# A change to a kernel

A Trainium2 kernel in Tile for eight cores. Each change is traced through the code before it is run; then its result is given, and at the end why.

## The inputs

From the reference program:

~~~python
D_MODEL = 1024
BATCH = 1
SEQ = 2048
DEPTH = 1
POOL_WIDTH = D_MODEL
POOL_GROUPS = 4
POOL_GROUP_WIDTH = POOL_WIDTH // POOL_GROUPS
POOL_WINDOWS = (2, 4, 8, 16)
GLA_HEADS = 4
GLA_KEY_WIDTH = D_MODEL // 2
GLA_VALUE_WIDTH = D_MODEL
GLA_HEAD_K = GLA_KEY_WIDTH // GLA_HEADS
GLA_HEAD_V = GLA_VALUE_WIDTH // GLA_HEADS
GLA_GATE_RANK = 16
GLA_GATE_NORMALIZER = 16.0
GLA_CHUNK = 64
N_BRANCHES = 2
RMS_EPS = 1e-6
IN_SPLITS = (POOL_WIDTH, POOL_WIDTH, GLA_KEY_WIDTH, GLA_KEY_WIDTH, GLA_VALUE_WIDTH, GLA_VALUE_WIDTH, GLA_GATE_RANK, GLA_GATE_RANK, D_MODEL, D_MODEL)
IN_WIDTH = sum(IN_SPLITS)
kernel_name = "hybrid_pool_gla_gated_block"
_drawn_inputs = setup_float32
def setup_float32(seed: int = 0) -> dict:
    key = jax.random.key(0)
    ks = jax.random.split(key, 20)
    def nrm(k, shape, scale):
        return jax.random.normal(k, shape, jnp.float32) * scale
    L = DEPTH
    return {
        "x": nrm(ks[0], (BATCH, SEQ, D_MODEL), 1.0),
        "c": nrm(ks[1], (BATCH, D_MODEL), 1.0),
        "w_ada": nrm(ks[2], (L, D_MODEL, 3 * D_MODEL), 0.5 * D_MODEL ** -0.5),
        "b_ada": nrm(ks[3], (L, 3 * D_MODEL), 0.02),
        "g_pre": 1.0 + nrm(ks[4], (L, D_MODEL), 0.02),
        "g_post": 1.0 + nrm(ks[5], (L, D_MODEL), 0.02),
        "w_in": nrm(ks[6], (L, D_MODEL, IN_WIDTH), D_MODEL ** -0.5),
        "pool_w": nrm(ks[7], (L, POOL_GROUPS, POOL_GROUP_WIDTH, POOL_GROUP_WIDTH), POOL_GROUP_WIDTH ** -0.5),
        "pool_scale": 1.0 + nrm(ks[8], (L, POOL_WIDTH), 0.02),
        "gk_up_fwd": nrm(ks[9], (L, GLA_GATE_RANK, GLA_KEY_WIDTH), GLA_GATE_RANK ** -0.5),
        "gk_bias_fwd": nrm(ks[10], (L, GLA_KEY_WIDTH), 0.02),
        "gk_up_bwd": nrm(ks[11], (L, GLA_GATE_RANK, GLA_KEY_WIDTH), GLA_GATE_RANK ** -0.5),
        "gk_bias_bwd": nrm(ks[12], (L, GLA_KEY_WIDTH), 0.02),
        "gla_norm_g": 1.0 + nrm(ks[13], (L, GLA_HEAD_V), 0.02),
        "w_proj_pool": nrm(ks[14], (L, POOL_WIDTH, D_MODEL), POOL_WIDTH ** -0.5),
        "w_proj_gla": nrm(ks[15], (L, GLA_VALUE_WIDTH, D_MODEL), GLA_VALUE_WIDTH ** -0.5),
        "w_out": nrm(ks[16], (L, D_MODEL, D_MODEL), D_MODEL ** -0.5),
    }
def setup_float32(seed=0):
    import zlib
    import numpy as np
    out = dict(_drawn_inputs(seed))
    spreads = {}
    factors = {'g_pre': 5.643,
     'g_post': 22.443,
     'pool_scale': 26.478,
     'gk_bias_fwd': 64.0,
     'gk_bias_bwd': 64.0,
     'gla_norm_g': 64.0}
    for name, (base, spread) in spreads.items():
        noise = np.random.default_rng([zlib.crc32(name.encode()), seed]).standard_normal(out[name].shape)
        drawn = base * np.exp(spread * noise) if base else spread * noise
        out[name] = jnp.asarray(drawn.astype(out[name].dtype))
    for name, factor in factors.items():
        out[name] = (out[name] * factor).astype(out[name].dtype)
    return out
def setup_inputs():
    return {k: jnp.asarray(v).astype(jnp.bfloat16) for k, v in setup_float32(0).items()}
~~~

## The kernel

This version passes the check below.

~~~python
import numpy as np
import concourse.bass as bass
from concourse import mybir
from concourse.libnrt import ArmIdentity
from concourse.kernels.custom_comms.operand import get_peer_info
F32 = mybir.dt.float32
BF = mybir.dt.bfloat16
U8 = mybir.dt.uint8
ALU = mybir.AluOpType
AF = mybir.ActivationFunctionType
ET = mybir.EngineType
GROUPS = [list(range(8))]
D = 1024
KT = 8
T = 256
WINDOWS = (2, 4, 8, 16)
O_PIN, O_PG, O_Q, O_K, O_V, O_GG, O_LF, O_LB, O_BP, O_BG = 0, 1024, 2048, 2560, 3072, 4096, 5120, 5136, 5152, 6176
PIECES = ((0, 0, 128), (1, 0, 64), (1, 64, 64))
GROUPED = (((1, 2, 4), (3, 5), (6, 7)), ((1,), (4, 5), (2, 6), (3, 7)), ((1,), (4, 5), (2, 6), (3, 7)))
SEM_OF = tuple({q: 4 * i + j for j, qs in enumerate(g) for q in qs} for i, g in enumerate(GROUPED))
LO, HI, ALL = slice(0, 512), slice(512, 1024), slice(0, 1024)
def sent_columns(i, q):
    return (LO, HI) if i == 2 and q in (2, 3, 6, 7) else (ALL,)
HT_ORDER = (0, 1, 6, 4, 2, 3, 7, 5)
SYNC = mybir.DependencyInfo(mybir.DependencyClass.Sync, mybir.DependencyReason.DATA)
def input_shard_spec():
    eight = ("core_a", "core_b", "hbm")
    return {"x": (None, eight, None), "c": (None, eight), "w_ada": (None, eight, None)}
def _edge_tables():
    tab = np.zeros((8, 4 * 16 + 16), dtype=np.float32)
    for r in range(8):
        for g, w in enumerate(WINDOWS):
            for e in range(16):
                pos = r * T + (e if e < 8 else T - 16 + e)
                cnt = min(pos + w // 2, 8 * T) - max(pos - w // 2, 0)
                tab[r, g * 16 + e] = w / cnt
        if r > 0:
            tab[r, 64 + r - 1] = 1.0
        if r < 7:
            tab[r, 72 + r + 1] = 1.0
    return tab
def kernel(tc, ins, outs):
    nc = tc.nc
    PE, ACT, DVE, POOL, SP = nc.tensor, nc.scalar, nc.vector, nc.gpsimd, nc.sync
    out = outs[0][0] if len(outs[0].shape) == 3 else outs[0][:, :]
    x = ins["x"][0]
    w_in = ins["w_in"][0].rearrange("(k p) n -> p k n", p=128)
    edge_dram = nc.inline_tensor(_edge_tables(), name="edge_tab")
    from contextlib import ExitStack
    es = ExitStack()
    with es:
        const = es.enter_context(tc.sbuf_pool(name="const", bufs=1))
        wpool = es.enter_context(tc.sbuf_pool(name="wpool", bufs=9))
        work = es.enter_context(tc.sbuf_pool(name="work", bufs=1))
        tmp = es.enter_context(tc.sbuf_pool(name="tmp", bufs=2))
        psum = es.enter_context(tc.psum_pool(name="psum", bufs=1))
        es.enter_context(tc.manual_schedule())
        def mm_ps(shape, dt=F32, name="mm"):
            return psum.tile(shape, dt, tag="mm", bufs=6, name=name)
        def aux_ps(shape, dt=F32, name="aux"):
            return psum.tile(shape, dt, tag="aux", bufs=2, name=name)
        ACT.preload_act_table_set("natural_log_exp_and_others")
        xt = const.tile([128, 2, D], BF, name="xt")
        SP.dma_start(out=xt[:, 0, :], in_=x[0:128, :])
        stage_c = const.tile([1, 128], BF, name="stage_c")
        SP.dma_start(out=stage_c[:], in_=ins["c"][:, :])
        SP.dma_start(out=xt[:, 1, :], in_=x[128:256, :])
        wada = work.tile([128, 3 * D], BF, tag="wada", name="wada")
        bada = const.tile([24, 128], BF, name="bada")
        def load_ada(c):
            return SP.dma_start(out=wada[:, c * D:(c + 1) * D], in_=ins["w_ada"][0][:, c * D:(c + 1) * D])
        load_ada(0)
        SP.dma_start(out=bada[:], in_=ins["b_ada"][0].rearrange("(j p) -> j p", p=128))
        load_ada(1)
        stage = const.tile([18, 128], BF, name="stage")
        SP.dma_start(out=stage[0:8, :], in_=ins["g_pre"][0].rearrange("(r f) -> r f", f=128))
        ones = const.tile([128, 128], BF, name="ones")
        DVE.memset(ones[:], 1.0)
        warm = const.tile([128, 512], BF, name="warm")
        DVE.memset(warm[:], 0.5)
        ident = const.tile([128, 128], BF, name="ident")
        POOL.affine_select(ident[:], ones[:], pattern=[[-1, 128]], compare_op=ALU.is_equal, fill=0.0, base=0, channel_multiplier=1)
        eighth = const.tile([24, 24], BF, name="eighth")
        DVE.tensor_scalar_mul(eighth[:], ident[0:24, 0:24], 0.125)
        epsc = const.tile([128, 1], F32, name="epsc")
        DVE.memset(epsc[:], 1e-6)
        ss = const.tile([128, 5], F32, name="ss")
        rstd = const.tile([128, 3], F32, name="rstd")
        pair = const.tile([128, 128], F32, name="pair")
        pair_b = const.tile([128, 128], BF, name="pair_b")
        mean_w = const.tile([128, 128], BF, name="mean_w")
        DVE.memset(mean_w[:], 1.0 / 256.0)
        wlr = const.tile([128, KT, 32], BF, name="wlr")
        lr = const.tile([128, 2, 128], BF, name="lr")
        DVE.memset(lr[:], 1.0)
        lrT = const.tile([128, T], BF, name="lrT")
        gup = const.tile([128, 256], BF, name="gup")
        SP.dma_start(out=wlr[:], in_=w_in[:, :, O_LF:O_LF + 32])
        def load(key, c0, t=None):
            t = wpool.tile([128, KT, 256], BF, tag="w", name=f"{key}{c0}") if t is None else t
            return t, SP.dma_start(out=t[:] , in_=ins[key][0].rearrange("(k p) n -> p k n", p=128)[:, :, c0:c0 + 256])
        def loads(key, c0, n):
            return [load(key, c0 + 256 * i)[0] for i in range(n)]
        wk = loads("w_in", O_K, 1)
        def gate_weights(d, what, n, row):
            for i in range(2):
                r0 = 64 * i + 32 * d + row
                SP.dma_start(out=gup[r0:r0 + n, :], in_=what[:, 256 * i:256 * i + 256])
        def gate_bias(d):
            gate_weights(d, ins[("gk_bias_fwd", "gk_bias_bwd")[d]], 1, 16)
        gate_weights(0, ins["gk_up_fwd"][0], 16, 0)
        gate_weights(1, ins["gk_up_bwd"][0], 16, 0)
        gate_bias(0)
        wps = mm_ps([128, 512], name="wps")
        def spin(n, cols=512):
            for _ in range(n):
                PE.matmul(wps[:, 0:cols], lhsT=ones[:], rhs=warm[:, 0:cols], start=True, stop=True)
        xT = [mm_ps([128, 4, 128], name=f"xT{j}") for j in range(4)]
        xn = work.tile([128, KT, T], BF, tag="asT", name="xn")
        diag = const.tile([128, 2, 128], BF, name="diag")
        junk = work.tile([128, 512], BF, name="junk")
        junk2 = work.tile([128, D], BF, tag="y1", name="junk2")
        bias = const.tile([128, 2], F32, name="bias")
        def x_squares(m):
            ACT.activation(junk[:, 0:512], xt[:, m, 0:512], AF.Square, accum_out=ss[:, 2 * m:2 * m + 1])
            DVE.scalar_tensor_tensor(junk2[:, 0:512], xt[:, m, 512:1024], 1.0, xt[:, m, 512:1024], op0=ALU.mult, op1=ALU.mult, accum_out=ss[:, 2 * m + 1:2 * m + 2])
            DVE.tensor_scalar(bias[:, m:m + 1], ss[:, 2 * m + 1:2 * m + 2], 1.0 / D, 1e-6, op0=ALU.mult, op1=ALU.add)
        def x_stats(m):
            ACT.activation(rstd[:, m:m + 1], ss[:, 2 * m:2 * m + 1], AF.Ln, scale=1.0 / D, bias=bias[:, m:m + 1])
            ACT.activation(rstd[:, m:m + 1], rstd[:, m:m + 1], AF.Exp, scale=-0.5)
        def x_transpose(m):
            for k in range(KT):
                PE.matmul(xT[2 * m + k // 4][:, k % 4, :], lhsT=xt[:, m, k * 128:(k + 1) * 128], rhs=diag[:, m, :], start=True, stop=True)
        def x_evac(m, engs):
            for half, eng in enumerate(engs):
                dst, src = xn[:, 4 * half:4 * half + 4, m * 128:(m + 1) * 128], xT[2 * m + half][:]
                if eng is ACT:
                    ACT.copy(dst, src)
                else:
                    DVE.tensor_copy(dst, src)
        ada = const.tile([128, 8, 16], F32, name="ada")
        seg = work.tile([128, 16, 65], F32, tag="p1", name="seg")
        g16 = [work.tile([128, 2, 16, 65], F32, tag=f"g16{d}", name=f"g16{d}") for d in range(2)]
        la = [g[:, 0] for g in g16]
        cum = [g[:, 1] for g in g16]
        tri_f = tmp.tile([128, 4, 128], BF, tag="tm1", bufs=5, name="tri_f")
        tri = const.tile([128, 4, 128], U8, name="tri")
        with tc.collective(replica_groups=GROUPS, shared_outs=[ada[:]], sems=1) as cc:
            POOL.memset(seg[:], 1.0)
            POOL.memset(seg[:, :, 0:1], 0.0)
            POOL.memset(la[0][:, :, 64:65], 0.0)
            POOL.memset(la[1][:, :, 0:1], 0.0)
            POOL.memset(tri_f[:], 1.0)
            POOL.affine_select(tri_f[:], tri_f[:], pattern=[[0, 4], [1, 128]], compare_op=ALU.is_ge, fill=0.0, base=0, channel_multiplier=-1)
            POOL.tensor_copy(tri[:], tri_f[:])
            for c in range(2):
                POOL.tensor_add(pair_b[:, 64 * c:64 * c + 64], ident[:, 0:64], ident[:, 64:128])
                POOL.tensor_copy(pair[:, 64 * c:64 * c + 64], ident[:, 0:64])
                POOL.tensor_add(pair[:, 64 * c:64 * c + 64], pair[:, 64 * c:64 * c + 64], ident[:, 64:128])
            spin(4)
            cps = aux_ps([128, 1], name="cps")
            PE.matmul(cps[:], lhsT=stage_c[:], rhs=ones[0:1, 0:1], start=True, stop=True)
            spin(4)
            x_squares(0)
            ce = const.tile([128, 1], F32, name="ce")
            ACT.activation(ce[:], cps[:], AF.Exp, scale=-1.0)
            x_stats(0)
            DVE.tensor_scalar_add(ce[:], ce[:], 1.0)
            DVE.reciprocal(ce[:], ce[:])
            sc = const.tile([128, 1], BF, name="sc")
            DVE.tensor_mul(sc[:], ce[:], cps[:])
            x_squares(1)
            x_stats(1)
            adaps = mm_ps([128, 16], name="adaps")
            def ada_columns(ps, j0, n):
                PE.matmul(ps[:], lhsT=bada[:], rhs=eighth[:, j0:j0 + n], start=True, stop=False)
                for j in range(n):
                    PE.matmul(ps[:, j:j + 1], lhsT=wada[:, (j0 + j) * 128:(j0 + j + 1) * 128], rhs=sc[:], start=False, stop=(j == n - 1))
            cols = const.tile([128, 18], F32, name="cols")
            for m in range(2):
                DVE.tensor_scalar_mul(diag[:, m, :], ident[:], rstd[:, m:m + 1])
            stps = aux_ps([128, 8], BF, name="stps")
            PE.transpose(stps[:], stage[0:8, :], ident[0:8, 0:8])
            DVE.tensor_copy(cols[:, 0:8], stps[:])
            ada_columns(adaps, 0, 16)
            x_transpose(0)
            x_transpose(1)
            ada_mine = const.tile([128, 16], F32, name="ada_mine")
            DVE.tensor_copy(ada_mine[:, 0:8], adaps[:, 0:8])
            ada_ready = DVE.scalar_tensor_tensor(ada_mine[:, 8:16], adaps[:, 8:16], 0.125, cols[:, 0:8], op0=ALU.add, op1=ALU.mult)
            (recv,) = cc.sems
            inc = cc.remote_dma_broadcast_einops(ada[:], ada_mine[:], remote_sem=recv, repeat="R p f -> S p R f")
            cc.wait_inc(recv, inc, acquire=[ada[:]])
        x_evac(0, (ACT, ACT))
        x_evac(1, (DVE, ACT))
        spin(3)
        ada_sum = const.tile([128, 16], F32, name="ada_sum")
        DVE.tensor_reduce(ada_sum[:], ada[:].rearrange("p r c -> p c r"), axis=mybir.AxisListType.X, op=ALU.add)
        shift, gs = ada_sum[:, 0:8], ada_sum[:, 8:16]
        hT = [const.tile([128, T], BF, name=f"hT{k}") for k in range(KT)]
        spin(2)
        for k in HT_ORDER:
            if k in (6, 7):
                ACT.activation(hT[k][:], xn[:, k, :], AF.Identity, bias=shift[:, k:k + 1], scale=gs[:, k:k + 1])
            else:
                eng = POOL if k in (4, 5) else DVE
                eng.tensor_scalar(hT[k][:], xn[:, k, :], gs[:, k:k + 1], shift[:, k:k + 1], op0=ALU.mult, op1=ALU.add)
        def own(k):
            return hT[k][:]
        def proj_pair(w, name):
            ps = mm_ps([128, 2, T], name=name)
            for i in range(2):
                for k in range(KT):
                    PE.matmul(ps[:, i, :], lhsT=w[:, k, i * 128:(i + 1) * 128], rhs=own(k), start=(k == 0), stop=(k == KT - 1))
            return ps
        t, dma = load("w_in", O_K + 256)
        tc.add_manual_dep(dma.ins, ada_ready.ins.name, SYNC, reason="the ada exchange goes first")
        wk.append(t)
        gate_bias(1)
        wpin = loads("w_in", O_PIN, 2)
        load_ada(2)
        wpin += loads("w_in", O_PIN + 512, 2)
        wv = loads("w_in", O_V, 4)
        edge = const.tile([128, 80], F32, name="edge")
        SP.dma_start(out=edge[:], in_=edge_dram[bass.ds(SP.partition_id(), 1), :].to_broadcast([128, 80]))
        SP.dma_start(out=stage[8:16, :], in_=ins["pool_scale"][0].rearrange("(r f) -> r f", f=128))
        SP.dma_start(out=stage[16:18, :], in_=ins["gla_norm_g"][0].rearrange("(r f) -> r f", f=128))
        wq = loads("w_in", O_Q, 2)
        ada_dram = nc.dram_tensor("gate_row", [1, D], F32)
        gg = const.tile([128, D], F32, name="gg")
        lrps = [aux_ps([128, 32], name=f"lrps{m}") for m in range(2)]
        kps0 = [mm_ps([128, T], name=f"kps0{i}") for i in range(2)]
        for k in HT_ORDER:
            first, last = k == HT_ORDER[0], k == HT_ORDER[-1]
            for m in range(2):
                PE.matmul(lrps[m][:], lhsT=hT[k][:, m * 128:(m + 1) * 128], rhs=wlr[:, k, :], start=first, stop=last)
            PE.matmul(kps0[0][:], lhsT=wk[0][:, k, 0:128], rhs=own(k), start=first, stop=last)
        for m in range(2):
            ACT.copy(lr[:, m, :].rearrange("p (i d c) -> p i d c", i=2, d=2)[:, :, :, 0:16],
                     lrps[m][:].rearrange("p (d c) -> p d c", d=2).unsqueeze(1).to_broadcast([128, 2, 2, 16]))
        kT = work.tile([128, 4, T], BF, tag="ke", bufs=1, name="kT")
        qT = work.tile([128, 4, T], BF, name="qT")
        def gate_logits():
            z = [[mm_ps([128, 2, T], name=f"z{d}{i}") for i in range(2)] for d in range(2)]
            for j in range(2):
                for d in range(2):
                    for i in range(2):
                        rows = slice(64 * i + 32 * d, 64 * i + 32 * d + 17)
                        PE.matmul(z[d][i][:, j, :], lhsT=gup[rows, j * 128:(j + 1) * 128], rhs=lrT[rows, :], start=True, stop=True)
            return [[t[:].rearrange("p a b -> p (a b)") for t in zd] for zd in z]
        az1 = work.tile([128, 2, 512], F32, tag="p12", name="az1")
        def log_decay(d, zs):
            azs = [tmp.tile([128, 512], F32, tag="az", name="az") if d == 0 else az1[:, i] for i in range(2)]
            for az, z in zip(azs, zs):
                ACT.activation(az[:], z, AF.Abs)
            for az in azs:
                ACT.activation(az[:], az[:], AF.Exp, scale=-1.0)
            for az in azs:
                ACT.activation(az[:], az[:], AF.Ln, bias=1.0)
            for i, (az, z) in enumerate(zip(azs, zs)):
                z3, az3 = z.rearrange("p (c t) -> p c t", t=64), az[:].rearrange("p (c t) -> p c t", t=64)
                DVE.scalar_tensor_tensor(la[d][:, 8 * i:8 * i + 8, d:d + 64], z3, 0.0, az3, op0=ALU.min, op1=ALU.subtract)
        Dc = const.tile([128, 2, 4, 4], F32, name="Dc")
        fA = const.tile([128, 2, 4, 2], F32, name="fA")
        fB = const.tile([128, 2, 4, 2], F32, name="fB")
        D12 = const.tile([128, 2, 4], F32, name="D12")
        tot = const.tile([128, 2, 4], F32, name="tot")
        ebig = [l[:, :, 0:64] for l in la]
        esml = [c[:, :, 0:64] for c in cum]
        def scan(d):
            DVE.tensor_tensor_scan(cum[d].rearrange("p a b -> p (a b)"), seg[:].rearrange("p a b -> p (a b)"),
                                   la[d].rearrange("p a b -> p (a b)"), 0.0, op0=ALU.mult, op1=ALU.add)
        def recentre(d):
            halves = cum[d].rearrange("p (g e) t -> p g e t", e=2)
            POOL.tensor_tensor(halves[:, :, 0, 0:64], halves[:, :, 0, 0:64], halves[:, :, 0, 64:65].to_broadcast([128, 8, 64]), op=ALU.subtract)
        def exps(d):
            ACT.activation(Dc[:, d].rearrange("p h c -> p (h c)"), cum[d][:, :, 64], AF.Exp, scale=1.0 / 16)
            ACT.activation(ebig[d], cum[d][:, :, 0:64], AF.Exp, scale=-1.0 / 16)
            ACT.activation(esml[d], cum[d][:, :, 0:64], AF.Exp, scale=1.0 / 16)
        def factors(d, eng):
            eng.tensor_mul(D12[:, d], Dc[:, d, :, 1], Dc[:, d, :, 2])
            eng.tensor_copy(fA[:, d, :, 1], Dc[:, d, :, 3])
            eng.tensor_mul(fA[:, d, :, 0], D12[:, d], Dc[:, d, :, 3])
            eng.tensor_copy(fB[:, d, :, 0], Dc[:, d, :, 0])
            eng.tensor_mul(fB[:, d, :, 1], D12[:, d], Dc[:, d, :, 0])
            eng.tensor_mul(tot[:, d], fB[:, d, :, 1], Dc[:, d, :, 3])
        def big(name):
            return work.tile([128, 4, T], BF, name=name)
        def c16(t):
            return t[:].rearrange("p h (c t) -> p (h c) t", c=4)
        def g8(t):
            return t[:].rearrange("p h (m t) -> p (h m) t", m=2)
        def core_scale(eng, dst, src, f):
            eng.tensor_tensor(g8(dst), g8(src), f.rearrange("p h m -> p (h m)").unsqueeze(2).to_broadcast([128, 8, 128]), op=ALU.mult)
        A = [big(f"A{d}") for d in range(2)]
        B = [big(f"B{d}") for d in range(2)]
        A256 = [big(f"A256{d}") for d in range(2)]
        B256 = [big(f"B256{d}") for d in range(2)]
        Ae = [work.tile([128, 4, 128], BF, name=f"Ae{d}") for d in range(2)]
        Bs = [work.tile([128, 4, 128], BF, name=f"Bs{d}") for d in range(2)]
        def project_k(ps, w, i):
            for k in range(KT):
                PE.matmul(ps, lhsT=w[:, k, i * 128:(i + 1) * 128], rhs=own(k), start=(k == 0), stop=(k == KT - 1))
        project_k(kps0[1][:], wk[0], 1)
        for i in range(2):
            DVE.tensor_copy(kT[:, i, :], kps0[i][:])
        lrtp = aux_ps([128, T], BF, name="lrtp")
        for m in range(2):
            PE.transpose(lrtp[:, m * 128:(m + 1) * 128], lr[:, m, :], ident[:])
        ACT.copy(lrT[:], lrtp[:])
        kps1 = mm_ps([128, 2, T], name="kps1")
        project_k(kps1[:, 0, :], wk[1], 0)
        zs = gate_logits()
        project_k(kps1[:, 1, :], wk[1], 1)
        DVE.tensor_copy(kT[:, 2:4, :], kps1[:])
        log_decay(0, zs[0])
        scan(0)
        recentre(0)
        log_decay(1, zs[1])
        scan(1)
        rec = const.tile([128, 8, 260], BF, name="rec")
        S = const.tile([128, 8, 256], BF, name="S")
        near = work.tile([128, 8, 136], F32, name="near")
        states = es.enter_context(ExitStack())
        cc = states.enter_context(tc.collective(replica_groups=GROUPS, shared_outs=[near[:], rec[:], S[:]], sems=3))
        U = work.tile([128, 8, T + 16], F32, name="U")
        for g in range(4):
            ps = proj_pair(wpin[g], f"pin{g}")
            ACT.copy(U[:, 2 * g:2 * g + 2, 8:8 + T], ps[:])
            if g == 2:
                exps(0)
                gps = aux_ps([128, 8], name="gps")
                ada_columns(gps, 16, 8)
        recentre(1)
        ends = const.tile([128, 136], F32, name="ends")
        ACT.copy(ends[:, 128:136], gps[:])
        for e, lo in ((0, 8), (1, T)):
            POOL.tensor_copy(ends[:, 64 * e:64 * e + 64].rearrange("p (c t) -> p c t", t=8), U[:, :, lo:lo + 8])
        inc = cc.remote_dma_broadcast_einops(near[:], ends[:], remote_sem=cc.sems[2], repeat="R p f -> S p R f")
        cc.wait_inc(cc.sems[2], inc, acquire=[near[:]])
        exps(1)
        def halo(eng, tag, side, lo):
            pick = tmp.tile([128, 8, 64], F32, tag=tag, bufs=1, name="pick")
            eng.tensor_tensor(pick[:], near[:, :, 64 - 64 * side:128 - 64 * side], edge[:, 64 + 8 * side:72 + 8 * side].unsqueeze(2).to_broadcast([128, 8, 64]), op=ALU.mult)
            eng.tensor_add(pick[:, 0:4], pick[:, 0:4], pick[:, 4:8])
            eng.tensor_add(pick[:, 0:2], pick[:, 0:2], pick[:, 2:4])
            p8 = pick[:].rearrange("p r (c t) -> p r c t", t=8)
            eng.tensor_add(U[:, :, lo:lo + 8], p8[:, 0], p8[:, 1])
        halo(POOL, "wsp", 0, 0)
        gate = const.tile([128, 4, 8], F32, name="gate")
        POOL.tensor_add(gate[:], near[:, 0:4, 128:136], near[:, 4:8, 128:136])
        POOL.tensor_add(gate[:, 0:2], gate[:, 0:2], gate[:, 2:4])
        POOL.tensor_add(gate[:, 0], gate[:, 0], gate[:, 1])
        POOL.dma_start(out=ada_dram[0].rearrange("(j p) -> p j", p=128), in_=gate[:, 0])
        factors(0, DVE)
        DVE.tensor_mul(c16(A[0]), c16(kT), ebig[0])
        core_scale(DVE, A256[0], A[0], fA[:, 0])
        factors(1, DVE)
        DVE.tensor_mul(c16(B[1]), c16(kT), esml[1])
        core_scale(DVE, B256[1], B[1], fB[:, 1])
        v = [const.tile([128, D], BF, name=f"v{m}") for m in range(2)]
        vps = {}
        def project_v(i, m, cs=(0, 1)):
            if 0 in cs:
                vps[i, m] = mm_ps([128, 512], name=f"vps{m}{i}")
            ps = vps[i, m]
            for c in cs:
                for k in range(KT):
                    PE.matmul(ps[:, c * 256:(c + 1) * 256], lhsT=hT[k][:, m * 128:(m + 1) * 128], rhs=wv[2 * i + c][:, k, :], start=(k == 0), stop=(k == KT - 1))
            if 1 in cs:
                ACT.copy(v[m][:, i * 512:(i + 1) * 512], ps[:])
        project_v(0, 0)
        project_v(0, 1)
        project_v(1, 0)
        stps = aux_ps([128, 18], BF, name="stps2")
        PE.transpose(stps[:], stage[:], ident[0:18, 0:18])
        DVE.tensor_copy(cols[:, 8:18], stps[:, 8:18])
        pay = const.tile([128, 8, 260], BF, name="pay")
        dec = pay[:, :, 256:260].rearrange("p (h x) e -> p h x e", x=2)
        st = const.tile([128, 8, 256], BF, name="st")
        POOL.memset(st[:, 0, 0:128], 0.0)
        POOL.memset(st[:, 7, 128:256], 0.0)
        def project_q(i):
            ps = proj_pair(wq[i], f"qps{i}")
            ACT.mul(qT[:, 2 * i:2 * i + 2, :], ps[:], 128.0 ** -0.5)
        def end_state(d):
            src = A256[0] if d == 0 else B256[1]
            tps = aux_ps([128, 8, 128], BF, name=f"ktps{d}")
            for h in range(4):
                for m in range(2):
                    PE.transpose(tps[:, h * 2 + m, :], src[:, h, m * 128:(m + 1) * 128], ident[:])
            ke = work.tile([128, 8, 128], BF, tag=("ke", "y0")[d], bufs=1, name=f"ke{d}")
            ACT.copy(ke[:], tps[:])
            return ke
        def end_kv(d, ke):
            for hp in range(2):
                ps = mm_ps([128, 2, 2, 128], name=f"kv{d}{hp}")
                for j in range(2):
                    h = hp * 2 + j
                    for m in range(2):
                        PE.matmul(ps[:, j].rearrange("p a b -> p (a b)"), lhsT=ke[:, h * 2 + m, :], rhs=v[m][:, h * 256:(h + 1) * 256], start=(m == 0), stop=(m == 1))
                DVE.tensor_copy(pay[:, hp * 4:hp * 4 + 4, d * 128:(d + 1) * 128], ps[:].rearrange("p a b c -> p (a b) c"))
        pooled = [const.tile([128, 2, T], BF, name=f"pooled{g}") for g in range(4)]
        def pool_group(g, eng):
            w, u = WINDOWS[g], U[:, 2 * g:2 * g + 2]
            n, step = T + 16, 1
            s = tmp.tile([128, 2, T + 16], F32, tag="wsp" if eng is POOL else "ws", bufs=1, name="ws")
            while step < w:
                n -= step
                src = u if step == 1 else s
                eng.tensor_add(s[:, :, 0:n], src[:, :, 0:n], src[:, :, step:step + n])
                step *= 2
            o = 8 - w // 2
            for e0, t0_ in ((0, 0), (8, T - 8)):
                eng.tensor_tensor(s[:, :, o + t0_:o + t0_ + 8], s[:, :, o + t0_:o + t0_ + 8],
                                  edge[:, g * 16 + e0:g * 16 + e0 + 8].unsqueeze(1).to_broadcast([128, 2, 8]), op=ALU.mult)
            def finish():
                DVE.scalar_tensor_tensor(pooled[g][:], s[:, :, o:o + T], 1.0 / w, u[:, :, 8:8 + T], op0=ALU.mult, op1=ALU.subtract)
            return finish
        for d in range(2):
            for xh_ in range(2):
                DVE.tensor_copy(dec[:, :, xh_, 2 * d], tot[:, d])
                DVE.tensor_sub(dec[:, :, xh_, 2 * d + 1], tot[:, d], dec[:, :, xh_, 2 * d])
        halo(DVE, "ws", 1, T + 8)
        ke0 = end_state(0)
        project_v(1, 1, (0,))
        ke1 = end_state(1)
        project_v(1, 1, (1,))
        pool_group(0, DVE)()
        end_kv(0, ke0)
        end_kv(1, ke1)
        inc = cc.remote_dma_broadcast_einops(rec[:], pay[:], remote_sem=cc.sems[0], rearrange="R P S F -> S P R F")
        cc.wait_inc(cc.sems[0], inc, acquire=[rec[:]])
        finish3 = pool_group(3, POOL)
        pool_group(1, DVE)()
        project_q(0)
        project_q(1)
        DVE.tensor_mul(c16(B[0]), c16(qT), esml[0])
        DVE.tensor_mul(c16(A[1]), c16(qT), ebig[1])
        pool_group(2, DVE)()
        finish3()
        wpg = loads("w_in", O_PG, 4)
        poolw = work.tile([128, 8, 256], BF, name="poolw")
        SP.dma_start(out=poolw[:], in_=ins["pool_w"][0].rearrange("g (k p) d -> p (g k) d", p=128))
        asT = work.tile([128, KT, T], BF, tag="asT", name="asT")
        def gated_pool(j):
            ps = proj_pair(wpg[j], f"pg{j}")
            spg = tmp.tile([128, 2, T], BF, tag="tm1", bufs=5, name="spg")
            ACT.activation(spg[:], ps[:], AF.Silu)
            return spg
        def gated_pool_out(j, spg):
            aps = mm_ps([128, 2, T], name=f"a{j}")
            for i in range(2):
                for k in range(2):
                    PE.matmul(aps[:, i, :], lhsT=poolw[:, j * 2 + k, i * 128:(i + 1) * 128], rhs=pooled[j][:, k, :], start=(k == 0), stop=(k == 1))
            for i in range(2):
                ct = j * 2 + i
                DVE.scalar_tensor_tensor(asT[:, ct, :], aps[:, i, :], cols[:, 8 + ct:9 + ct], spg[:, i, :], op0=ALU.mult, op1=ALU.mult)
        ACT.preload_act_table_set("silu_and_others")
        spg0 = gated_pool(0)
        spg1 = gated_pool(1)
        rdec = const.tile([128, 8, 2], F32, name="rdec")
        for d in range(2):
            DVE.tensor_add(rdec[:, :, d], rec[:, :, 256 + 2 * d], rec[:, :, 257 + 2 * d])
        curs = [None, None]
        for step in range(7):
            for d in range(2):
                a_, b_ = (step, step + 1) if d == 0 else (7 - step, 6 - step)
                nxt = work.tile([128, 128], F32, tag=f"S{d}", bufs=2, name=f"S{d}")
                kv = rec[:, a_, d * 128:(d + 1) * 128]
                if curs[d] is None:
                    DVE.tensor_copy(nxt[:], kv)
                else:
                    DVE.scalar_tensor_tensor(nxt[:], curs[d][:], rdec[:, a_, d:d + 1], kv, op0=ALU.mult, op1=ALU.add)
                POOL.tensor_copy(st[:, b_, d * 128:(d + 1) * 128], nxt[:])
                curs[d] = nxt
        inc = cc.remote_dma_broadcast_einops(S[:], st[:], remote_sem=cc.sems[1], rearrange="R P S F -> S P R F")
        cc.wait_inc(cc.sems[1], inc, acquire=[S[:]])
        core_scale(POOL, A256[1], A[1], fA[:, 1])
        core_scale(POOL, B256[0], B[0], fB[:, 0])
        def half_scale(eng, dst, src, lo, f):
            eng.tensor_tensor(dst[:], src[:, :, lo:lo + 128], f.unsqueeze(2).to_broadcast([128, 4, 128]), op=ALU.mult)
        for d in range(2):
            half_scale(POOL, Ae[d], A[d], 0, Dc[:, d, :, 1])
            half_scale(POOL, Bs[d], B[d], 128, Dc[:, d, :, 2])
        gated_pool_out(0, spg0)
        spg2 = gated_pool(2)
        gated_pool_out(1, spg1)
        spg3 = gated_pool(3)
        wgg = loads("w_in", O_GG, 4)
        wbp = loads("w_in", O_BP, 4)
        gpost = work.tile([128, D], BF, tag="ke", bufs=1, name="gpost")
        SP.dma_start(out=gpost[:], in_=ins["g_post"][:, :].to_broadcast([128, D]))
        SP.dma_start(out=gg[:], in_=ada_dram[:, :].to_broadcast([128, D]))
        wbg = loads("w_in", O_BG, 4)
        wpp = loads("w_proj_pool", 0, 4)
        wpgl = loads("w_proj_gla", 0, 4)
        wo = loads("w_out", 0, 1)
        spare = work.tile([128, 2, KT, 256], BF, tag="U", name="spare")
        for i, t in enumerate((work.tile([128, KT, 256], BF, tag="near", name="spare1"), spare[:, 0], spare[:, 1])):
            wo.append(load("w_out", 256 * (i + 1), t)[0])
        sg = const.tile([128, KT, T], BF, name="sg")
        tbp = work.tile([128, KT, T], BF, tag="wada", name="tbp")
        late = work.tile([128, 3, KT, T], BF, tag="p12", name="late")
        og, mg, tbg = late[:, 0], late[:, 1], late[:, 2]
        for j in range(4):
            ps = proj_pair(wgg[j], f"gg{j}")
            ACT.activation(sg[:, 2 * j:2 * j + 2, :], ps[:], AF.Silu)
            if j in (1, 2):
                gated_pool_out(1 + j, (spg2, spg3)[j - 1])
        for j in range(4):
            ps = proj_pair(wbp[j], f"bp{j}")
            ACT.activation(tbp[:, 2 * j:2 * j + 2, :], ps[:], AF.Tanh, scale=0.5)
        scT = [work.tile([128, 4, T], BF, tag=f"scT{m}", name=f"scT{m}") for m in range(2)]
        t0, t1 = slice(0, 128), slice(128, 256)
        for m, ts in enumerate((t0, t1)):
            fps = mm_ps([128, 4, 128], name=f"f{m}")
            bps = mm_ps([128, 4, 128], name=f"b{m}")
            for h in range(4):
                PE.matmul(bps[:, h, :], lhsT=B[1][:, h, ts], rhs=A[1][:, h, ts], start=True, stop=True)
            for h in range(4):
                PE.matmul(fps[:, h, :], lhsT=A[0][:, h, ts], rhs=B[0][:, h, ts], start=True, stop=True)
            ACT.copy(scT[m][:, :, ts], bps[:])
            DVE.copy_predicated(scT[m][:, :, ts], tri[:], fps[:])
        for m, ts, lh, rh in ((0, t1, Ae[0], Bs[0]), (1, t0, Bs[1], Ae[1])):
            ops_ = mm_ps([128, 4, 128], name=f"off{m}")
            for h in range(4):
                PE.matmul(ops_[:, h, :], lhsT=lh[:, h, :], rhs=rh[:, h, :], start=True, stop=True)
            ACT.copy(scT[m][:, :, ts], ops_[:])
        for j in range(4):
            ps = proj_pair(wbg[j], f"bg{j}")
            ACT.activation(tbg[:, 2 * j:2 * j + 2, :], ps[:], AF.Tanh, scale=0.5)
        POOL.tensor_scalar_mul(gpost[:], gpost[:], 0.5)
        POOL.tensor_mul(gg[:], gg[:], gpost[:])
        x2 = work.tile([64, 2, 512], BF, tag="A0", name="x2")
        gg2 = work.tile([128, 512], F32, tag="A1", name="gg2")
        for g, cs in enumerate((LO, HI)):
            rows = slice(64 * g, 64 * g + 64)
            POOL.tensor_copy(gg2[rows, :], gg[rows, cs])
            POOL.tensor_copy(x2[:, g, :], xt[rows, 1, LO])
        states.close()
        ev = [work.tile([128, 7, D], BF, tag=f"g16{m}", name=f"ev{m}") for m in range(2)]
        cc = es.enter_context(tc.collective(replica_groups=GROUPS, shared_outs=[e[:] for e in ev], sems=12))
        ACT.preload_act_table_set("natural_log_exp_and_others")
        ops_h, sqs = [None] * 4, [None] * 4
        def o_head(h):
            ps = mm_ps([128, 2, T], name=f"o{h}")
            for i in range(2):
                r = 2 * h + i
                for m in range(2):
                    PE.matmul(ps[:, i, :], lhsT=v[m][:, r * 128:(r + 1) * 128], rhs=scT[m][:, h, :], start=(m == 0), stop=False)
                PE.matmul(ps[:, i, :], lhsT=S[:, r, 0:128], rhs=B256[0][:, h, :], start=False, stop=False)
                PE.matmul(ps[:, i, :], lhsT=S[:, r, 128:256], rhs=A256[1][:, h, :], start=False, stop=True)
            sq = tmp.tile([128, 2, T], BF, tag="tm1", bufs=5, name="sq")
            ACT.activation(sq[:], ps[:], AF.Square)
            DVE.tensor_add(sq[:, 0, :], sq[:, 0, :], sq[:, 1, :])
            ops_h[h], sqs[h] = ps, sq
        def o_norm(h):
            ms = aux_ps([128, T], name=f"ms{h}")
            PE.matmul(ms[:], lhsT=mean_w[:], rhs=sqs[h][:, 0, :], start=True, stop=True)
            rs = tmp.tile([128, T], F32, tag="rs", name="rs")
            ACT.activation(rs[:], ms[:], AF.Ln, bias=epsc[:])
            ACT.activation(rs[:], rs[:], AF.Exp, scale=-0.5)
            t = tmp.tile([128, 2, T], BF, tag="tm1", bufs=5, name="og_t")
            for i in range(2):
                DVE.scalar_tensor_tensor(t[:, i, :], ops_h[h][:, i, :], cols[:, 16 + i:17 + i], rs[:], op0=ALU.mult, op1=ALU.mult)
            DVE.tensor_mul(og[:, 2 * h:2 * h + 2, :], t[:], sg[:, 2 * h:2 * h + 2, :])
        yp = work.tile([128, KT, T], BF, tag="p1", name="yp")
        def y_pool(j, t0_, n):
            ts = slice(t0_, t0_ + n)
            yps = mm_ps([128, 2, n], name=f"ypp{t0_}{j}")
            for i in range(2):
                for k in range(KT):
                    PE.matmul(yps[:, i, :], lhsT=wpp[j][:, k, i * 128:(i + 1) * 128], rhs=asT[:, k, ts], start=(k == 0), stop=(k == KT - 1))
            DVE.scalar_tensor_tensor(yp[:, 2 * j:2 * j + 2, ts], tbp[:, 2 * j:2 * j + 2, ts], 1.0, yps[:], op0=ALU.add, op1=ALU.mult)
        o_head(0)
        o_head(1)
        o_head(2)
        o_norm(0)
        o_head(3)
        o_norm(1)
        y_pool(0, 0, 128)
        o_norm(2)
        y_pool(1, 0, 128)
        o_norm(3)
        y_pool(2, 0, 128)
        y_pool(3, 0, 128)
        def y_gla(m, p0, n, half):
            ts, cs = slice(m * 128 + p0, m * 128 + p0 + n), slice(4 * half, 4 * half + 4)
            yps = mm_ps([128, 4, n], name=f"ygp{m}{p0}{half}")
            for i in range(4):
                w = wpgl[2 * half + i // 2]
                for k in range(KT):
                    PE.matmul(yps[:, i, :], lhsT=w[:, k, (i % 2) * 128:(i % 2 + 1) * 128], rhs=og[:, k, ts], start=(k == 0), stop=(k == KT - 1))
            def merge():
                t = tmp.tile([128, 4, n], BF, tag="tm1", bufs=5, name="yg_t")
                DVE.scalar_tensor_tensor(t[:], tbg[:, cs, ts], 1.0, yps[:], op0=ALU.add, op1=ALU.mult)
                DVE.tensor_add(mg[:, cs, ts], t[:], yp[:, cs, ts])
            return merge
        y = [work.tile([128, D], BF, tag=f"y{m}", name=f"y{m}") for m in range(2)]
        def out_tile(m):
            ssq = tmp.tile([128, 4], F32, tag="ssq", name="ssq")
            yt = work.tile([128, D], BF, tag="B0", name="yt")
            pss = [mm_ps([128, 256], name=f"out{m}{c}") for c in range(4)]
            for ks in ((0, 1, 2, 3), (4, 5, 6, 7)):
                for c in range(4):
                    for k in ks:
                        PE.matmul(pss[c][:], lhsT=mg[:, k, m * 128:(m + 1) * 128], rhs=wo[c][:, k, :], start=(k == 0), stop=(k == KT - 1))
            r = tmp.tile([128, 1], F32, tag="r", name="r")
            rb = tmp.tile([128, 1], F32, tag="rb", name="rb")
            last = aux_ps([128, 2], name=f"last{m}")
            for c in range(4):
                ACT.activation(junk[:, 0:256], pss[c][:], AF.Square, scale=0.5, accum_out=ssq[:, c:c + 1] if c < 3 else last[:, 0:1])
                if c == 3:
                    ACT.activation(last[:, 1:2], last[:, 0:1], AF.Ln, scale=1.0 / D, bias=rb[:])
                    ACT.activation(r[:], last[:, 1:2], AF.Exp, scale=-0.5)
                if c == 2:
                    DVE.tensor_reduce(rb[:], ssq[:, 0:3], axis=mybir.AxisListType.X, op=ALU.add)
                    DVE.tensor_scalar(rb[:], rb[:], 1.0 / D, 1e-6, op0=ALU.mult, op1=ALU.add)
                DVE.tensor_mul(yt[:, c * 256:(c + 1) * 256], pss[c][:], gg[:, c * 256:(c + 1) * 256])
            def finish():
                ACT.mul(yt[:, HI], yt[:, HI], r[:])
                DVE.scalar_tensor_tensor(y[0][:, LO], yt[:, LO], r[:], xt[:, 0, LO], op0=ALU.mult, op1=ALU.add)
                DVE.tensor_add(y[0][:, HI], yt[:, HI], xt[:, 0, HI])
            return finish
        def out_half(p0, before=lambda: None, last=False):
            ts = slice(128 + p0, 192 + p0)
            chunks = (slice(0, 256), slice(256, 384), slice(384, 512)) if last else (slice(0, 256), slice(256, 512))
            pss = [mm_ps([128, cs.stop - cs.start], name=f"out{p0}{c}") for c, cs in enumerate(chunks)]
            for ks in ((0, 1, 2, 3), (4, 5, 6, 7)):
                for c, cs in enumerate(chunks):
                    ws = slice(cs.start % 256, cs.start % 256 + cs.stop - cs.start)
                    for k in ks:
                        for g in range(2):
                            PE.matmul(pss[c][64 * g:64 * g + 64, :], lhsT=mg[:, k, ts], rhs=wo[2 * g + cs.start // 256][:, k, ws], start=(k == 0), stop=(k == KT - 1))
            before()
            sq2 = tmp.tile([128, 3], F32, tag="ssq", name="sq2")
            for c, cs in enumerate(chunks):
                ACT.activation(junk[:, 0:cs.stop - cs.start], pss[c][:], AF.Square, scale=0.5, accum_out=sq2[:, c:c + 1])
                DVE.tensor_mul(yts[:, p0 // 64, cs], pss[c][:], gg2[:, cs])
            parts = [(pair, sq2[:, c:c + 1]) for c in range(len(chunks))]
            if not last:
                hi = tmp.tile([128, 2], BF, tag="sqh", name="sqh")
                lo = tmp.tile([128, 2], BF, tag="sql", name="sql")
                DVE.tensor_copy(hi[:], sq2[:, 0:2])
                DVE.tensor_sub(lo[:], sq2[:, 0:2], hi[:])
                parts = [(pair_b, t[:, c:c + 1]) for c in range(2) for t in (hi, lo)]
            r = tmp.tile([128, 1], F32, tag="r", name="r")
            def row_sums():
                total = aux_ps([128, 1], name=f"sum{p0}")
                for i, (w, sq) in enumerate(parts):
                    for rows in (slice(0, 64), slice(64, 128)) if last else (slice(0, 128),):
                        PE.matmul(total[rows, :], lhsT=w[:, rows], rhs=sq, start=(i == 0), stop=(i == len(parts) - 1))
                ACT.activation(r[:], total[:], AF.Ln, scale=1.0 / D, bias=epsc[:])
                ACT.activation(r[:], r[:], AF.Exp, scale=-0.5)
            def finish(between=lambda: None):
                rows, low, high = slice(p0, p0 + 64), slice(0, 64), slice(64, 128)
                ACT.mul(y[1][rows, HI], yts[high, p0 // 64, :], r[high, :])
                DVE.scalar_tensor_tensor(y[1][rows, LO], yts[low, p0 // 64, :], r[low, :], x2[:, p0 // 64, :], op0=ALU.mult, op1=ALU.add)
                between()
                DVE.tensor_add(y[1][rows, HI], y[1][rows, HI], xt[rows, 1, HI])
            return row_sums, finish
        for j in range(3):
            y_pool(j, 128, 64)
        y_gla(0, 0, 128, 0)()
        y_gla(0, 0, 128, 1)()
        finish = out_tile(0)
        yts = work.tile([128, 2, 512], BF, tag="B1", name="yts")
        finish()
        y_pool(3, 128, 64)
        y_gla(1, 0, 64, 0)()
        y_gla(1, 0, 64, 1)()
        for j in range(2):
            y_pool(j, 192, 64)
        row_sums, finish = out_half(0)
        for j in range(2, 4):
            y_pool(j, 192, 64)
        row_sums()
        finish(y_gla(1, 64, 64, 0))
        y_gla(1, 64, 64, 1)()
        row_sums, finish = out_half(64, last=True)
        row_sums()
        finish()
        by_logical = {}
        for kk in range(128):
            a = ArmIdentity(kk, n=128)
            by_logical[a.logical] = a
        outv = out.rearrange("(r m p) d -> m p r d", r=8, m=2)
        for arm in tc.SwitchCoreId(engines=[ET.Pool, ET.SP], n=128):
            rank = arm.logical % 8
            first = arm.logical - rank
            if rank == 0:
                cc.wait_entry_barrier(synchronizes=[])
                def engines_of(q):
                    return get_peer_info(by_logical[first + q].pa, arm.pa).peer_dma_mask.bit_count()
                for i, (m, p0, n) in enumerate(PIECES):
                    ps_ = slice(p0, p0 + n)
                    (POOL if m else SP).dma_start(out=outv[m, ps_, 0, :], in_=y[m][ps_, :])
                    for qs in GROUPED[i]:
                        cc.wait_inc(cc.sems[SEM_OF[i][qs[0]]], sum(engines_of(q) * len(sent_columns(i, q)) for q in qs), acquire=[ev[m][ps_, q - 1, :] for q in qs])
                        for run in ((1,), (2, 4)) if qs == (1, 2, 4) else (qs,):
                            d = run[1] - run[0] if len(run) > 1 else 1
                            rows, slots = slice(run[0], run[-1] + 1, d), slice(run[0] - 1, run[-1], d)
                            SP.dma_start(out=outv[m, ps_, rows, :], in_=ev[m][ps_, slots, :])
            else:
                to = get_peer_info(arm.pa, by_logical[first].pa)
                for i, (m, p0, n) in enumerate(PIECES):
                    ps_ = slice(p0, p0 + n)
                    for cs in sent_columns(i, rank):
                        cc.remote_dma(ev[m][ps_, rank - 1, cs], y[m][ps_, cs], remote_sem=cc.sems[SEM_OF[i][rank]], pid=to.peer_pid,
                                      routing_id=to.peer_routing_id, dma_engine_mask=to.peer_dma_mask)
~~~

## The check

Each version is built for the chip and then run in the instruction-level simulator with its race detector on. The run must end, and the outputs must be finite and agree with the reference within bounds. A version can fail by a data race, a semaphore race, a deadlock, NaN or inf, wrong values, a read of memory that it has not written, or a refusal by the build. The simulator fills memory that was never written with NaN and refuses most reads of bytes that still belong to an earlier tile. Tile gives a tile its slot at its first write; tiles of one tag take their slots in the order in which the code first writes them, while other ready work may be reordered; a deadlock over slots is found when the kernel is built. The race detector takes semaphore waits and drains, with what follows from them, as order. Queue order serves between TensorE's matmuls and transposes, except in the row-tile case below; on another engine it does not order a compute instruction's write after an earlier compute instruction's read, whatever the distance. It also counts as data races, when nothing orders them, two engines on one PSUM bank and 32-partition quadrant, reads included; two matmuls from different row tiles of one tiling mode into one bank and quadrant; and two Pool instructions in which different Q7 cores both read or both write the same 16 partitions, the cores being counted from each operand's start partition. A wait on an engine's compute instruction covers its earlier compute instructions. Most reads of SBUF or PSUM bytes last written under another tensor's name are refused, padding included.

## Change 1, to the kernel above

~~~diff
--- before.py
+++ after.py
@@ -177,17 +177,19 @@
                 for j in range(n):
                     PE.matmul(ps[:, j:j + 1], lhsT=wada[:, (j0 + j) * 128:(j0 + j + 1) * 128], rhs=sc[:], start=False, stop=(j == n - 1))
             cols = const.tile([128, 18], F32, name="cols")
-            for m in range(2):
+            def x_diag(m):
                 DVE.tensor_scalar_mul(diag[:, m, :], ident[:], rstd[:, m:m + 1])
+            ada_columns(adaps, 0, 16)
             stps = aux_ps([128, 8], BF, name="stps")
             PE.transpose(stps[:], stage[0:8, :], ident[0:8, 0:8])
-            DVE.tensor_copy(cols[:, 0:8], stps[:])
-            ada_columns(adaps, 0, 16)
+            x_diag(0)
             x_transpose(0)
             x_transpose(1)
+            DVE.tensor_copy(cols[:, 0:8], stps[:])
             ada_mine = const.tile([128, 16], F32, name="ada_mine")
             DVE.tensor_copy(ada_mine[:, 0:8], adaps[:, 0:8])
             ada_ready = DVE.scalar_tensor_tensor(ada_mine[:, 8:16], adaps[:, 8:16], 0.125, cols[:, 0:8], op0=ALU.add, op1=ALU.mult)
+            x_diag(1)
             (recv,) = cc.sems
             inc = cc.remote_dma_broadcast_einops(ada[:], ada_mine[:], remote_sem=recv, repeat="R p f -> S p R f")
             cc.wait_inc(recv, inc, acquire=[ada[:]])
~~~

### Trace

1. The diff has one hunk, inside the first collective block.
 - The loop that wrote `diag[:, 0, :]` and `diag[:, 1, :]` becomes a function `x_diag(m)`. It touches SBUF `diag` [128, 2, 128] BF, `ident` and `rstd`.
 - `ada_columns(adaps, 0, 16)` moves ahead of the `stps` transpose (PSUM tags "mm" and "aux").
 - `x_diag(0)` is called before `x_transpose(0)`.
 - The copy `cols[:, 0:8]` from `stps` moves behind both x transposes.
 - `x_diag(1)` is called after `ada_ready`.

2. Does the moved `ada_columns` find its inputs? It reads `bada`, `eighth`, `wada` columns 0 to 2047 and `sc`. The loads `load_ada(0)`, `load_ada(1)` and `bada` are issued far above, and `DVE.tensor_mul(sc[:], ce[:], cps[:])` stands before both the old and the new place. Every read therefore has an earlier writer.

3. Do the PSUM slots change? The "mm" tag has 6 slots. First writes come in the order `wps` (spin), `adaps`, `xT0`, `xT1`, `xT2`, `xT3`, which makes six, and `adaps` still precedes the xT tiles. In "aux", `cps` is first written by its matmul and `stps` by `PE.transpose(stps[:], ...)`: two tiles in two slots. No first write needs a release that the new order delays.

4. Does the later `cols` copy reach its reader? `DVE.tensor_copy(cols[:, 0:8], stps[:])` precedes `ada_ready`, whose `in1` is `cols[:, 0:8]`. The read follows the write in the code, so a dependency is recorded. `stps` is next displaced by `lrps`, much later. `cols[:, 8:18]` is written later by the `stps2` copy and is not read here.

5. Which bytes do the x transposes read? The body is `PE.matmul(xT[2 * m + k // 4][:, k % 4, :], lhsT=xt[:, m, k * 128:(k + 1) * 128], rhs=diag[:, m, :], ...)`.
 - m=0, k=0: writes `xT[0][:, 0, :]`, reads `diag[:, 0, :]`, bytes 0 to 255 of the tile's row. `x_diag(0)` wrote these just before, from `rstd[:, 0:1]`.
 - m=0, k=7: writes `xT[1][:, 3, :]` with the same rhs.
 - m=1, k=0: writes `xT[2][:, 0, :]`, reads `diag[:, 1, :]`, bytes 256 to 511.
 - m=1, k=7: writes `xT[3][:, 3, :]`, again with `diag[:, 1, :]`.

6. Who has written `diag[:, 1, :]` by then? The name `diag` occurs in its `const.tile` line, in `x_diag` and in `x_transpose`. There is no memset of it. The only writer of half 1 is `x_diag(1)`, which the code places after `x_transpose(1)`, the copies to `ada_mine` and `ada_ready`.

7. Could the scheduler move `x_diag(1)` ahead of the matmuls? Dependencies follow the order in which the code issues accesses. The matmuls read bytes 256 to 511 first and `x_diag(1)` writes them afterwards, so this pair is a write after a read: the write waits for the eight matmuls. Synchronisation thus enforces the wrong order rather than leaving a race. The block is also under `tc.manual_schedule()`.

8. Could those bytes hold a valid old value? `diag` has its own name as tag in `const` with bufs=1, and the kernel runs the section once, so there is no earlier trip that filled half 1. Its slot exists because `x_diag(0)` made the first write, yet that covers only half 0. Half 1 is unwritten memory, filled with NaN in the simulator.

9. What follows downstream? The products in `xT[2]` and `xT[3]` would be NaN, `x_evac(1, (DVE, ACT))` would put them into `xn[:, :, 128:256]`, and every `hT` would carry them for tokens 128 to 255. The offending read itself comes earlier, at the first matmul of `x_transpose(1)`, on all eight cores.

10. Are the operands of the late `x_diag(1)` legal? It is a DVE `tensor_scalar_mul` from SBUF `ident` with the pointer scalar `rstd[:, 1:2]`, all from partition 0. It is legal, but its result has no reader left.

11. Weighing: the moves of `ada_columns` and the `cols` copy close. The certain fault is the read of `diag[:, 1, :]` before its only write, on every schedule. The forecast is a failure as a read of never-written memory; NaN spreading into `xn` would be the consequence of the same read.

Verdict before the run: it reads memory that it has not written, or goes out of bounds (chance of passing: 2 in 100).

### Result

The version read memory that it had not written, or went out of bounds.

~~~text
concourse.bass_interp.WorkerFailure: Worker process crashed during simulation: 1 (exit code 1), 2 (exit code 1), 3 (exit code 1), 4 (exit code 1), 5 (exit code 1), 6 (exit code 1), 7 (exit code 1), 8 (exit code 1)
Worker 1 raised RuntimeError: Attempt to read data for sbuf tensor diag_160 (id: 27) accessed memory that's uninitialized
(The other workers' errors are in this exception's `raised`, and on stderr.)
~~~

## Trying a fix

Steps 5, 6 and 8 of the trace found this fault: the message names `diag`, and half 1 of it is read by the matmuls of `x_transpose(1)` while its only writer, `x_diag(1)`, stands behind `ada_ready`. The transpose has to come after that writer.

~~~diff
--- before.py
+++ after.py
@@ -185,5 +185,4 @@
             x_diag(0)
             x_transpose(0)
-            x_transpose(1)
             DVE.tensor_copy(cols[:, 0:8], stps[:])
             ada_mine = const.tile([128, 16], F32, name="ada_mine")
@@ -191,4 +190,5 @@
             ada_ready = DVE.scalar_tensor_tensor(ada_mine[:, 8:16], adaps[:, 8:16], 0.125, cols[:, 0:8], op0=ALU.add, op1=ALU.mult)
             x_diag(1)
+            x_transpose(1)
             (recv,) = cc.sems
             inc = cc.remote_dma_broadcast_einops(ada[:], ada_mine[:], remote_sem=recv, repeat="R p f -> S p R f")
~~~

`x_diag(1)` now writes `diag[:, 1, :]` before `x_transpose(1)` reads it, and the DVE work for the ada exchange still precedes `x_diag(1)`. The first writes under tag "mm" keep their order, `wps`, `adaps`, `xT0` to `xT3`, six tiles in six slots. The moved matmuls stay inside the collective block and wait for nothing from it; `x_evac(1, (DVE, ACT))` still follows them. The remaining risk is a second fault that the crash hid, and it looks small. Chance of passing: 94 in 100.

The patched version passed the check.

The pass confirms that `diag[:, 1, :]` now has its writer ahead of its reader; the patched version was not run on a chip. It cures the fault and keeps `x_diag(1)` behind `ada_ready`. It gives up the place of `x_transpose(1)` directly behind `x_transpose(0)`: its matmuls now wait for a write that follows `ada_ready` in the code. Calling `x_diag(1)` before the old place of `x_transpose(1)` would also mend the order, but would take that write out from behind `ada_ready`.

## Why change 1 failed

The deciding rule comes from the code's order and the check's rule on unwritten memory: a write issued after a read cannot supply it. Before the change, `for m in range(2):` wrote both halves of `diag` ahead of both transposes.

A chip would be harmed too (not run): the write still comes after the read there, so the matmuls would take whatever bytes SBUF holds, and tokens 128 to 255 of `xn` would be wrong unless those bytes happened to be the right ones.

The trace in hindsight. The forecast before the first run was right, and by the real cause. Step 6 decided it by listing every mention of `diag`; step 7 excluded a rescue by reordering, and step 8 an older value.

The NaN in `xT[2]` and `xT[3]` of step 9 was not reached, since the simulator refused the read. The patched version keeps the moved `ada_columns` and `cols` copy and passes, which agrees with steps 2 to 4.

To carry over. When a loop that prepares several slices is split into calls per slice, check for each slice that its own write still precedes its first reader in the code, since Tile orders a later write behind an earlier read.
